# A change to a kernel

A Trainium2 kernel in raw Bass. Each change is traced through the code before it is run; then its result is given, and at the end why.

## The inputs

From the reference program:

~~~python
D_MODEL = 1024
BATCH = 1
SEQ = 256
DEPTH = 2
CHUNK = 64
N_META = 16
ROPE_THETA = 10000.0
EPS = 1e-6
A_HEADS = 4
A_DK = 128
A_DV = 128
A_CONV = 4
B_HEADS = 4
B_DH = 128
IDX_HEADS = 8
IDX_DIM = 64
TOPK_MAX = 256
TOPK_DIV = 4
Q_BLOCK = 64
D_FF = 2816
FFN_CONV = 3
A_WIDTH = A_HEADS * A_DV
B_WIDTH = B_HEADS * B_DH
IN_SPLITS = (A_HEADS * A_DK, A_HEADS * A_DK, A_WIDTH, A_WIDTH, A_HEADS, A_HEADS,
             B_WIDTH, B_DH, B_DH, IDX_HEADS * IDX_DIM, IDX_DIM, IDX_HEADS)
IN_COLS = sum(IN_SPLITS)
SPLIT_POINTS = tuple(int(c) for c in np.cumsum(IN_SPLITS)[:-1])
BLOCK = 128
A_HEADS_2 = 8
A_HEAD_DIM = 64
A_WIDTH_2 = A_HEADS_2 * A_HEAD_DIM
DILATED = ((128, 1), (512, 4), (2048, 16))
B_WIDTH_2 = D_MODEL - A_WIDTH_2
SCONV_WIDTH = 3
IN_SPLITS_2 = (A_WIDTH_2, A_WIDTH_2, A_WIDTH_2, B_WIDTH_2, B_WIDTH_2, B_WIDTH_2)
IN_WIDTH = sum(IN_SPLITS_2)
RET_HEADS = 4
RET_KDIM = D_MODEL // RET_HEADS
RET_VDIM = 2 * D_MODEL // RET_HEADS
RET_CHUNK = 128
def setup_inputs(seed=0):
    out = dict(first_inputs(seed))
    for name, value in second_inputs(seed + 1).items():
        if name != "x":
            out[name + "_2"] = value
    return out
def setup_inputs(seed=0):
    import zlib
    import numpy as np
    out = dict(_drawn_inputs(seed))
    spreads = {}
    factors = {'a_out_norm': 3.113,
     'q_norm': 5.896,
     'k_norm': 7.864,
     'even_q_gain_2': 8.0,
     'even_k_gain_2': 8.0,
     'odd_norm_2': 3.732,
     'ret_gn_gain_2': 7.271,
     'ffn_norm_2': 3.486}
    for name, (base, spread) in spreads.items():
        noise = np.random.default_rng([zlib.crc32(name.encode()), seed]).standard_normal(out[name].shape)
        drawn = base * np.exp(spread * noise) if base else spread * noise
        out[name] = __import__('jax').numpy.asarray(drawn.astype(out[name].dtype))
    for name, factor in factors.items():
        out[name] = (out[name] * factor).astype(out[name].dtype)
    return out
~~~

## The kernel

This version passes the check below. Parts that the changes do not touch are left out, as marked.

~~~python
import math
from contextlib import ExitStack
import numpy as np
import concourse.bass as bass
from concourse import mybir
F32 = mybir.dt.float32
F32R = mybir.dt.float32r
ACT = mybir.ActivationFunctionType
ALU = mybir.AluOpType
AX = mybir.AxisListType.X
ds = bass.ds
P = 128
D = 1024
DC = D // P
DEPTH = 2
SEQ = 256
META = 16
# ... lines 18 to 31 left out
TB = [(0, META), (META, P), (META + P, P)]
KEYS = [at + n for at, n in TB]
UPPER = (4, 5, 6)
# ... lines 35 to 39 left out
M_IN, M_GATE, M_BRANCH, M_OUT, M_UP, M_DOWN, M_LAYER = 0, 7, 11, 13, 15, 26, 32
R_IN, R_GATE, R_BRANCH, R_OUT, R_UP, R_DOWN, R_LAYER = 0, 7, 11, 13, 15, 26, 28
# ... lines 42 to 55 left out
    parts, at = [], {}
    def put(name, a):
        at[name] = sum(x.shape[1] for x in parts)
# ... lines 59 to 124 left out
    def wait(self, n=None):
        self.eng.wait_ge(self.sem, self.base + (self.n if n is None else n))
JOBS = (
    ["ms1", "ssq", "ssk", "ta", "sik", "gc", "tv"]
# ... lines 129 to 137 left out
IX_HEADS = (
# ... lines 139 to 148 left out
PER = {
# ... lines 150 to 152 left out
    "conv": 12, "silu": 3, "sq_heads": 2, "sq_att": 1, "sq_ik": 1, "rn": 2, "roots": 2, "stored_q": 16, "roots_q": 16, "stored_k": 16, "roots_k": 16, "qk_unit": 2, "att_unit": 3,
    "sp_in": 1, "sp_ln": 1, "gt": 2, "eg": 4, "dec": 3, "kdx": 1, "qe": 1,
    "rates_out": 3 * 16, "rates_in": 3 * 16, "rates_exp": 1, "rope_cos": 4, "rope_sin": 4, "swapped": 2 * 4 * 16, "keys_crossed": 2 * 16, "queries_crossed": 2 * 16, "rope": 4, "score": 6, "ml": 2 * len(UPPER), "mt_out": 3 * 16, "mt_in": 3 * 16, "solved": 1, "bt_out": 2 * 16, "b_out": 3 * 16, "x_back": 2 * 16, "a_back": 3 * 16,
    "nmx": 3, "soft": 2, "pn": 3, "ob_h": 3, "sqo": 3, "rno": 4, "oa": 4, "oa_h": 4, "oa_l": 4,
    "gates": 12, "y": 8, "yh": 4, "yl": 4,
# ... lines 158 to 164 stand in the diff
def bf(ap, axis, shape):
    return ap.unsqueeze(axis).to_broadcast(shape)
def build(nc, a, places, out):
    ctx = ExitStack()
    consts_at1, consts_at2, n1, n2 = places
    with ctx:
        sem = {name: ctx.enter_context(nc.semaphore(name)) for name in PER if name not in ("panel_in", "lin_read")}
# ... lines 172 to 174 left out
        lin_read = [ctx.enter_context(nc.semaphore(f"lin_read{i}")) for i in range(4)]
        aux_full = [ctx.enter_context(nc.semaphore(f"aux_full{i}")) for i in range(4)]
        aux_read = [ctx.enter_context(nc.semaphore(f"aux_read{i}")) for i in range(4)]
        lin = [ctx.enter_context(nc.psum_tensor(f"lin{i}", [P, 512], F32)) for i in range(4)]
# ... lines 179 to 181 left out
        def tile(name, shape, at, dt=F32):
# ... lines 183 to 199 left out
        ident, ones = const("ident", P), const("ones", P)
        eps_col, lnq_col = const("cols", 1), c1[:, consts_at1["cols"] + 1:consts_at1["cols"] + 2]
        one_col = c1[:, consts_at1["cols"] + 2:consts_at1["cols"] + 3]
        rawT, o = tile("rawT", [P, 24, T], arena)
# ... lines 204 to 228 left out
        bvT, iab_at = tile("bvT", [P, T], x_at)
# ... lines 230 to 275 left out
        S, _ = tile("S", [P, 4, P], mixer_tail + 4 * DC * T)
        Pm, _ = tile("Pm", [P, 4, T], mt_at)
# ... lines 278 to 287 left out
        PT, pt_end = tile("PT", [P, 3, 4 * P], mixer_tail)
# ... lines 289 to 295 left out
        ikr, o = tile("ikr", [P, T], o)
        vtok, o = tile("vtok", [P, 3, P], o)
# ... lines 298 to 335 left out
        raw8, e_at = tile("raw8", [P, 8, SEQ], arena)
        vtk, e_at = tile("vtk", [P, 2, 512], e_at)
# ... lines 338 to 341 left out
        PTe, e_at = tile("PTe", [P, 2, 8 * P], e_at)
        PTe0, _ = tile("PTe0", [P, 8 * P], e_at)
# ... lines 344 to 395 left out
        def tok(b):
            return slice(TB[b][0], TB[b][0] + TB[b][1])
        def cdyn(x, width=1):
            return ds(x, width)
        def full(name, l, it=0):
            b, n, step = PLACE[name]
            return aux_full[b], l * AUX_PER[b] + n + it * step
# ... lines 403 to 405 left out
        def bank(name):
            return aux[PLACE[name][0]]
        def emptied(name):
            return aux_read[PLACE[name][0]]
        def filled(name):
            return aux_full[PLACE[name][0]]
# ... lines 412 to 423 left out
        def split_lo(dve, m, s, n=PANEL):
            dve.wait_ge(sem["panel_done"], 2 * m + s + 1)
            for h in range(2):
                ks = slice(4 * h, 4 * h + 4)
                dve.wait_ge(sem["whi"], 4 * m + 2 * s + h + 1)
                nc.vector.tensor_tensor(wL[:, s, ks, 0:n], stage[:, s, ks, 0:n], wH[:, s, ks, 0:n].bitcast(F32), ALU.subtract).then_inc(sem["wlo"], 1)
        def multiply(pe, m, s, rnd, groups, width, start=True, stop=True, banks=lin, late=None, behind_first=False, rows_=P):
# ... lines 431 to 447 left out
        def multiply_first(pe, m, rnd, groups, width, hi_ready, lo_ready, at_once=False):
# ... lines 449 to 471 left out
        def multiply_raw(pe, m, rnd, groups, width, g, mean_square=None, squares=None):
# ... lines 473 to 531 left out
        def _(sp):
# ... lines 533 to 549 left out
            def layer(l):
                m0, r0 = l * M_LAYER, l * R_LAYER
# ... lines 552 to 690 left out
        def _(pool):
# ... lines 692 to 727 left out
            pool.wait_ge(sem["nl"], DEPTH * PER["nl"])
# ... lines 729 to 738 left out
        def _(pe):
            def begin(name, l, it=0):
                b, n, step = PLACE[name]
                if n > 1:
                    pe.wait_ge(aux_read[b], l * AUX_PER[b] + n - 1 + it * step)
                return aux[b]
            def mm(o_, l_, r_, start=True, stop=True):
                return nc.tensor.matmul(o_, l_, r_, start=start, stop=stop)
# ... lines 747 to 753 left out
            def mean_square(name, l, which, ts):
# ... lines 755 to 759 left out
                t.then_inc(filled(name), 1)
            def layer(l):
                m0, r0 = l * M_LAYER, l * R_LAYER
                ts, w_ts = kept(l), count(kept(l))
                us, w_us = finished(l), count(finished(l))
                if l == 0:
# ... lines 766 to 775 left out
                    squares(3).then_inc(filled("ms1"), 1)
# ... lines 777 to 780 left out
                def w_in(i, s):
                    cols = slice(META if i == 3 else 0, T)
                    multiply(pe, m0 + i, s, r0 + i, halves(s, nH[:, :, cols], nL[:, :, cols]), count(cols))
                multiply_second(pe, m0 + 1, r0 + 1, halves(0, nH, nL), T,
# ... lines 785 to 789 left out
                multiply(pe, m0 + 5, 0, r0 + 5, [(0, slice(0, NARROW), [(k, nH[:, k, :], nL[:, k, :]) for k in range(DC)])], T, rows_=NARROW)
                pe.wait_ge(sem["sq_heads"], at("sq_heads", l, 2))
                def head_squares(name, x):
                    ps = begin(name, l)
                    for h in range(4):
                        t = mm(ps[32 * h:32 * h + 32, 0:T], ones[:, 0:32], x[:, h, :])
                    t.then_inc(filled(name), 1)
                def turned(name, x, p0, n, there):
                    ps = begin(name, l)
                    pe.wait_ge(*there)
                    for b in range(3):
                        t = nc.tensor.transpose(ps[0:TB[b][1], b * n:(b + 1) * n], x[p0:p0 + n, tok(b)], ident[p0:p0 + n, p0:p0 + n])
                    t.then_inc(filled(name), 1)
                head_squares("ssq", sqh[:, 0:4])
                head_squares("ssk", sqh[:, 4:8])
                turned("ta", iab, IDX_DIM, 16, (sem["iab"], at("iab", l, 1)))
                pe.wait_ge(sem["sq_ik"], at("sq_ik", l, 1))
                mm(begin("sik", l)[:, 0:T], ones, sq_ik[:, :]).then_inc(filled("sik"), 1)
                w_in(5, 1)
                pe.wait_ge(sem["tables_in"], 32)
                pe.wait_ge(sem["gt"], at("gt", l, 1))
                ps = begin("gc", l)
                for b in (1, 2, 0):
# ... lines 813 to 819 stand in the diff
                def decays(b):
                    n = TB[b][1]
                    ps = begin(f"gb{b}", l)
                    if b == 0:
                        pe.wait_ge(sem["gt"], at("gt", l, 2))
                        mm(ps[:, 0:4 * n], ones[0:n, :], gtri0.rearrange("p h c -> p (h c)")).then_inc(filled("gb0"), 1)
# ... lines 826 to 828 left out
                    t.then_inc(filled(f"gb{b}"), 1)
                def keys_and_queries(b):
                    n = TB[b][1]
                    pe.wait_ge(sem["qk_unit"], at("qk_unit", l, 2))
                    for name, off in ((f"kk{b}", 4), (f"qk{b}", 0)):
                        ps = begin(name, l)
                        for h in range(4):
                            t = mm(ps[0:n, h * n:(h + 1) * n], cT[:, 4 + h, tok(b)], cT[:, off + h, tok(b)])
                        t.then_inc(filled(name), 1)
# ... lines 838 to 840 left out
                keys_and_queries(0)
                keys_and_queries(1)
                decays(2)
                keys_and_queries(2)
                w_in(6, 1)
                def index_products(j):
                    pe.wait_ge(sem["rope"], at("rope", l, 2))
                    w = (j + 1) * P
                    for e, heads in enumerate(IX_HEADS[j]):
                        name = f"ix{j}{e}"
                        ps = begin(name, l)
                        for n, h in enumerate(heads):
                            r = 64 * (h % 2)
                            t = mm(ps[:, n * w:(n + 1) * w], rawT[r:r + 64, 20 + h // 2, tok(j + 1)], ikr[r:r + 64, META:META + w])
                        t.then_inc(filled(name), 1)
                def below(level):
                    for b in (1, 2):
                        if level > UPPER[0]:
                            pe.wait_ge(*read(f"X{b}_{level - 1}", l))
                        else:
                            pe.wait_ge(sem["x_back"], at("x_back", l, 32))
                        pe.wait_ge(sem["ml"], at("ml", l, 2 * (level - UPPER[0]) + b))
                    name, last = f"Y_{level}", level == UPPER[-1]
                    ps = begin(name, l)
                    for h in range(4):
                        for b in (1, 2):
                            if last:
                                to, rows_ = ps[HALF:P, (4 * (b - 1) + h) * HALF:(4 * (b - 1) + h + 1) * HALF], slice(0, HALF)
                            else:
                                to, rows_ = ps[half_rows(b), h * HALF:(h + 1) * HALF], slice(0, P)
                            t = mm(to, ML[b][rows_, h, 0:HALF], first_halves(X[b], level)[rows_, h])
                    t.then_inc(filled(name), 1)
                    if last:
                        for b in (1, 2):
                            ps = begin(f"T{b}_{level}", l)
                            for h in range(4):
                                t = nc.tensor.transpose(ps[:, h * P:(h + 1) * P], X[b][:, h, :], ident)
                            t.then_inc(filled(f"T{b}_{level}"), 1)
                    elif level > UPPER[0]:
                        ps = begin(f"T_{level}", l)
                        for h in range(4):
                            for b in (1, 2):
                                for g in range(2):
                                    p0 = (b - 1) * HALF + 32 * g
                                    t = mm(ps[p0:p0 + 32, h * P:(h + 1) * P], X[b][:, h, 64 * g + 32:64 * g + 64], ident)
                        t.then_inc(filled(f"T_{level}"), 1)
                def joined(level):
                    pe.wait_ge(*read(f"Y_{level}", l))
                    if level < UPPER[-1]:
                        pe.wait_ge(*(read(f"T_{level}", l) if level > UPPER[0] else (sem["a_back"], at("a_back", l, 48))))
                        ps = [begin(f"X{b}_{level}", l) for b in (1, 2)]
                        for h in range(4):
                            for b in (1, 2):
                                t = mm(ps[b - 1][:, h * HALF:(h + 1) * HALF], late_rows[half_rows(b), h, :], Y[half_rows(b), 0, h, :])
                                if h == 3:
                                    t.then_inc(filled(f"X{b}_{level}"), 1)
                        return
                    for b in (1, 2):
# ... lines 899 to 902 left out
                        t.then_inc(filled(f"A{b}"), 1)
# ... lines 904 to 908 left out
                for h, name in enumerate([f"sbq{h}" for h in range(4)] + ["sbk"]):
                    mm(begin(name, l)[:, 0:T], ones, sq_att[:, h, :]).then_inc(filled(name), 1)
                below(4)
                for b in range(3):
                    n = TB[b][1]
                    for name, off in ((f"kt{b}", 4), (f"vt{b}", 8)):
# ... lines 915 to 919 left out
                        t.then_inc(filled(name), 1)
# ... lines 921 to 925 left out
                def scores(j):
                    if j == 0:
# ... lines 928 to 931 left out
                        t.then_inc(filled("s0"), 1)
                        return
                    for h in range(4):
                        name = f"s{'abcd'[h]}{j}"
                        mm(begin(name, l)[:, 0:KEYS[j]], rawT[:, 16 + h, tok(j)], bkr[:, 0:KEYS[j]]).then_inc(filled(name), 1)
                def state_seen(b):
# ... lines 938 to 941 left out
                    t.then_inc(filled(f"kS{b}"), 1)
                def new_values(b):
# ... lines 944 to 953 left out
                    t.then_inc(filled(f"vn{b}"), 1)
                def delta_out(b):
                    n = TB[b][1]
# ... lines 957 to 959 left out
                    ps = begin(f"o{b}", l)
                    for h in range(4):
                        if b:
                            mm(ps[:, h * n:(h + 1) * n], S[:, h, :], cT[:, h, tok(b)], True, False)
                        t = mm(ps[:, h * n:(h + 1) * n], vn[0:n, h, :], QD[b][:, h, :], b == 0, True)
                    t.then_inc(filled(f"o{b}"), 1)
                    if b < 2:
                        ps = begin(f"dS{b}", l)
                        for h in range(4):
                            t = mm(ps[:, h * P:(h + 1) * P], kd[0:n, b, h, :], vn[0:n, h, :])
                        t.then_inc(filled(f"dS{b}"), 1)
                def weights_turned(j):
                    pe.wait_ge(sem["pn"], at("pn", l, 1 + j))
                    if j == 0:
                        ps = begin("pt0", l)
                        stand(pe, "pe_stood")
                        for h in range(4):
                            t = nc.tensor.transpose(ps[0:META, h * META:(h + 1) * META], P0[:, h, :], ident[0:META, 0:META])
                        t.then_inc(filled("pt0"), 1)
                        return
                    for b in range(j + 1):
# ... lines 981 to 987 stand in the diff
                    ps = bank(f"pv{j}") if parts[0] else begin(f"pv{j}", l)
                    if j == 0:
                        pe.wait_ge(*read("pt0", l))
# ... lines 991 to 999 stand in the diff
                below(6)
                new_values(0)
                scores(0)
                gate(2, [1])
# ... lines 1004 to 1022 left out
                for h in range(4):
                    mm(begin(f"so{h}", l)[:, 0:T], ones, sqo[:, h, :]).then_inc(filled(f"so{h}"), 1)
# ... lines 1025 to 1027 left out
                with pe.Fori(0, 2) as i:
# ... lines 1029 to 1036 left out
                    for b in range(4):
                        pe.sem_inc(filled(f"br{b}"), 1)
# ... lines 1039 to 1060 left out
            L = DEPTH
# ... lines 1062 to 1076 left out
            def mean_square2(name, which):
                ps = begin(name, L)
                pe.wait_ge(*((sem["sq"], at("sq", L, 4)) if which == 1 else (sem["sq2"], 4 * (which - 1))))
# ... lines 1080 to 1082 left out
                t.then_inc(filled(name), 1)
# ... lines 1084 to 1087 left out
            def mlp2(name, which, m, r):
# ... lines 1089 to 1095 left out
                def down(i, p, chunks):
                    k0, n = DOWN_K[p % 3]
                    pe.wait_ge(sem["al2"], FC * (which // 2 - 1) + k0 + n)
                    multiply(pe, m + 11 + 3 * i + p // 2, p % 2, r + 11 + i,
                             [(2 * (p // 3) + c, slice(c * P, c * P + P), [(k, aH2[:, k0 + k, :], aL2[:, k0 + k, :]) for k in range(n)])
# ... lines 1101 to 1110 left out
                down(1, 5, (0,))
                down(1, 5, (1,))
            first_pair("ems", 1, M_E, R_E)
            pe.wait_ge(sem["nl2"], 4)
            def even(i, s):
                multiply(pe, M_E + i, s, R_E + i, halves(s, nH2, nL2), SEQ)
            def even_scores(j):
                keys = (j + 1) * P
                for e, heads in enumerate([(0, 2, 4, 6), (1, 3, 5, 7)] if j == 0 else [(0, 2), (1, 3), (4, 6), (5, 7)]):
                    name = f"e{j}{e}"
                    ps = begin(name, L)
                    for n, h in enumerate(heads):
                        r = 64 * (h % 2)
                        t = mm(ps[:, n * keys:(n + 1) * keys], raw8[r:r + 64, h // 2, j * P:j * P + P], raw8[r:r + 64, 4 + h // 2, 0:keys])
                    t.then_inc(filled(name), 1)
            def even_turned(j):
                pe.wait_ge(sem["epn"], 1 + j)
                src = Pe if j else Pe0
                for g in range(2):
                    for b in range(j + 1):
                        name = f"et{j}{g}" + (str(b) if j else "")
                        ps = begin(name, L)
                        for h in range(4):
                            t = nc.tensor.transpose(ps[:, h * P:(h + 1) * P], src[:, 4 * g + h, b * P:b * P + P], ident)
                        t.then_inc(filled(name), 1)
            def even_values(j):
                for name in ("et100", "et101", "et110", "et111") if j else ("et00", "et01"):
                    pe.wait_ge(*read(name, L))
                for b in range(4):
                    pe.wait_ge(lin_read[b], R_E + 5)
                ps = begin(f"ev{j}", L)
                for h in range(8):
                    r = 64 * (h % 2)
                    for b in range(j + 1):
                        t = mm(ps[r:r + 64, (h // 2) * P:(h // 2 + 1) * P], vtk[:, b, h * 64:h * 64 + 64], (PTe[:, b] if j else PTe0)[:, h * P:(h + 1) * P], b == 0, b == j)
                t.then_inc(filled(f"ev{j}"), 1)
            for s in range(2):
                even(1, s)
            even(2, 0)
            pe.wait_ge(sem["esq"], 2)
            for c in range(4):
                mm(begin(f"eq{c}", L)[:, :], const("half", P), sqe[:, 2 * c:2 * c + 2, :].rearrange("p c t -> p (c t)")).then_inc(filled(f"eq{c}"), 1)
            even(2, 1)
# ... lines 1154 to 1166 left out
            def branch_ready(pair):
                return read("ev1", L) if pair < 2 else (sem["eb_l"], pair - 1)
# ... lines 1169 to 1182 left out
            for h in range(4):
# ... lines 1184 to 1188 left out
                t.then_inc(filled(f"os{h}"), 1)
# ... lines 1190 to 1194 left out
            for h in range(4):
                pe.wait_ge(*read(f"os{h}", L))
                for e in range(2):
# ... lines 1198 to 1203 left out
                    t.then_inc(filled(name), 1)
            odd_g(0, 1)
            for h in range(4):
                pe.wait_ge(sem["osum"], h // 2 + 1)
                mm(begin(f"ow{h}", L)[:, 0:SEQ], ones, sq16[:, 4 * h, :]).then_inc(filled(f"ow{h}"), 1)
# ... lines 1209 to 1220 left out
        def _(act):
            own = Own(act, sem["act_own"])
            Exp, Ln, Copy, Square, Silu, Relu = ACT.Exp, ACT.Ln, ACT.Copy, ACT.Square, ACT.Silu, ACT.Relu
# ... lines 1224 to 1237 left out
            for pair in range(DC // 2):
# ... lines 1239 to 1242 left out
                if pair in (0, 3):
                    for q in ((0,) if pair == 0 else (1, 2, 3)):
                        square(q, slice(0, T)).then_inc(sem["sq"], 1)
# ... lines 1246 to 1251 left out
            def norm(l, which, name, ts, m):
                act.wait_ge(*full(name, l))
                f(rs[:, ts], bank(name)[:, 0:count(ts)], Ln, bias=eps_col, scale=1.0 / D).then_inc(emptied(name), 1)
# ... lines 1255 to 1257 left out
                for pair in range(DC // 2):
                    act.wait_ge(sem["n"], at("n", l, DC * (which - 1) + 2 * pair + 2))
                    f(nH[:, 2 * pair:2 * pair + 2, ts], nT[:, 2 * pair:2 * pair + 2, ts], Copy).then_inc(sem["nh"], 1)
            def layer(l):
# ... lines 1262 to 1266 left out
                m0, r0 = l * M_LAYER, l * R_LAYER
# ... lines 1268 to 1306 left out
                f(iab[IDX_DIM:NARROW, :], lin[0][IDX_DIM:NARROW, 0:T], Copy).then_inc(sem["iab"], 1)
# ... lines 1308 to 1311 left out
                def root_log(names, to, scale, h0=0):
                    for h, name in enumerate(names):
                        act.wait_ge(*full(name, l))
                        f(to[:, h0 + h, :], bank(name)[:, 0:T], Ln, bias=eps_col, scale=scale).then_inc(emptied(name), 1)
                def root(last, to, bias_, counter="rn"):
                    act.wait_ge(*read(last, l))
# ... lines 1318 to 1321 left out
                def turned(name, to, n):
                    act.wait_ge(*full(name, l))
                    own.done(f(to[0:META, 0, :], bank(name)[0:META, 0:n], Copy))
                    f(to[:, 1:3, :], bank(name)[:, n:3 * n].rearrange("p (b n) -> p b n", b=2), Copy).then_inc(emptied(name), 1)
                turned("ta", ab, 16)
# ... lines 1327 to 1335 left out
                for p0 in (0, IDX_DIM):
                    t = f(ikr[p0:p0 + IDX_DIM, :], lin[0][0:IDX_DIM, 0:T], Copy)
# ... lines 1338 to 1343 left out
                act.wait_ge(sem["panel_done"], 2 * (m0 + 5) + 4)
                for b, to in ((3, bvT), (2, bkr)):
                    f(to[:, :], lin[b][:, 0:T], Copy).then_inc(lin_read[b], 1)
                act.wait_ge(*full("gc", l))
                own.done(f(gcs[0:META, 0, :], bank("gc")[0:META, 0:4], Copy))
# ... lines 1349 to 1355 stand in the diff
                    n = TB[b][1]
                    act.wait_ge(*full(f"gb{b}", l))
                    act.wait_ge(sem["qk_unit"], at("qk_unit", l, 1))
                    f(eg[:, :, tok(b)], bank(f"gb{b}")[:, 0:4 * n].rearrange("p (h c) -> p h c", h=4), Exp).then_inc(sem["eg"], 1)
                    act.wait_ge(*read(f"gb{b}", l))
# ... lines 1361 to 1367 left out
                for b in range(2):
                    f(rawT[:, 16 + b:17 + b, :], lin[b][:, 0:T].unsqueeze(1), Copy).then_inc(lin_read[b], 1)
                w_in(6, lambda b: rawT[:, 16 + b:17 + b, :], slots=(1,))
# ... lines 1371 to 1374 left out
                def gate(i):
                    x = rawT[:, 4 * i:4 * i + 4, ts]
                    for b in range(4):
                        act.wait_ge(lin_read[b], r0 + R_GATE + i + 1)
# ... lines 1379 to 1383 left out
                def index_relu(j):
                    for e in range(len(IX_HEADS[j])):
                        name = f"ix{j}{e}"
                        act.wait_ge(*full(name, l))
                        if e >= 2:
                            act.wait_ge(sem["score"], at("score", l, e - 1))
                        f(rl[:, (2 * j + e) % 4, :], bank(name)[:, :], Relu).then_inc(emptied(name), 1)
                def inverse_read(name, to):
                    act.wait_ge(*full(name, l))
                    f(to, bank(name)[:, 0:4 * to.shape[2]].rearrange("p (h c) -> p h c", h=4), Copy).then_inc(emptied(name), 1)
                def below(level):
# ... lines 1395 to 1400 left out
                    act.wait_ge(*full(name, l))
                    f(Y[HALF:P], bank(name)[HALF:P, :].rearrange("p (b h c) -> p b h c", b=2, h=4), Copy).then_inc(emptied(name), 1)
# ... lines 1403 to 1405 left out
                for b in range(4):
                    act.wait_ge(lin_read[b], r0 + 7)
# ... lines 1408 to 1416 left out
                for b in range(3):
                    n = TB[b][1]
                    act.wait_ge(*full(f"vt{b}", l))
                    f(vt[0:n, b], bank(f"vt{b}")[0:n, :].rearrange("p (h d) -> p h d", h=4), Copy).then_inc(emptied(f"vt{b}"), 1)
# ... lines 1421 to 1425 left out
                def new_values(b):
                    n = TB[b][1]
                    act.wait_ge(*full(f"vn{b}", l))
                    f(vn[0:n], bank(f"vn{b}")[0:n, :].rearrange("p (h d) -> p h d", h=4), Copy).then_inc(emptied(f"vn{b}"), 1)
                def delta_out(b):
                    act.wait_ge(sem["qe"], at("qe", l, 1))
                    act.wait_ge(*full(f"o{b}", l))
                    ps = bank(f"o{b}")[:, 0:4 * TB[b][1]].rearrange("p (h c) -> p h c", h=4)
                    f(sqo[:, :, tok(b)], ps, Square).then_inc(sem["sqo"], 1)
                    f(oA[:, :, tok(b)], ps, Copy).then_inc(emptied(f"o{b}"), 1)
                def softmax(j):
                    n = P if j else META
                    act.wait_ge(sem["nmx"], at("nmx", l, 1 + j))
                    for h in range(4):
                        src, to = (Pm[:, h, 0:KEYS[j]], Pm[:, h, 0:KEYS[j]]) if j else (bank("s0")[0:META, h * META:(h + 1) * META], P0[:, h, :])
                        e = f(to, src, Exp, scale=P ** -0.5, bias=nmx[0:n, j, h:h + 1], accum_out=sm[0:n, j, h:h + 1])
# ... lines 1442 to 1448 stand in the diff
                def weighted_values(j):
                    act.wait_ge(*full(f"pv{j}", l))
                    f(oH[:, 4:8, tok(j)], bank(f"pv{j}")[:, 0:4 * TB[j][1]].rearrange("p (h c) -> p h c", h=4), Copy).then_inc(sem["ob_h"], 1)
                new_values(0)
# ... lines 1453 to 1471 left out
                for h in range(4):
                    act.wait_ge(*full(f"so{h}", l))
                    f(rno[:, h, :], bank(f"so{h}")[:, 0:T], Ln, bias=eps_col, scale=1.0 / P).then_inc(emptied(f"so{h}"), 1)
# ... lines 1475 to 1477 left out
                for h in range(4):
                    act.wait_ge(sem["oa"], at("oa", l, h + 1))
                    f(oH[:, h, :], zT[:, h, :], Copy).then_inc(sem["oa_h"], 1)
                gate_hi(3, [1])
                gate(3)
                with act.Fori(0, 2) as i:
                    for s in range(2):
# ... lines 1485 to 1487 left out
                        f(nH[:, two, ts], yT[:, two, ts], Copy).then_inc(sem["yh"], 1)
                with act.Fori(0, 2) as i:
                    for s in range(2):
                        split_hi(act, m0 + M_OUT + i + 1, s)
                        for c in range(2):
                            act.wait_ge(lin_read[2 * s + c], r0 + R_OUT + i + 1)
# ... lines 1494 to 1497 left out
                def up(i, first):
# ... lines 1499 to 1502 left out
                    for c in range(2):
# ... lines 1504 to 1506 left out
                        f(u[:, c, 0:w_us], x[:, w_ts - w_us:w_ts], Copy, scale=parL[:, ds(K_FCONV + 2 * FC + 2 * i + c, 1)]).then_inc(sem["tap"], 1)
# ... lines 1508 to 1511 left out
                    for c in range(2):
                        act.wait_ge(*((sem["xgs"], 2 * l + c + 1) if first else (lin_read[2 + c], r + 1)))
                        f(aH[:, ds(2 * i + c, 1), 0:w_us], av[:, c, 0:w_us].unsqueeze(1), Copy).then_inc(sem["ah"], 1)
# ... lines 1515 to 1518 left out
                with act.Fori(0, 2) as i:
                    for p in range(6):
                        split_hi(act, m0 + M_DOWN + 3 * i + p // 2 + 1, p % 2)
                        if p % 3 == 2:
                            for c in range(2):
                                act.wait_ge(lin_read[2 * (p // 3) + c], r0 + R_DOWN + i + 1)
# ... lines 1525 to 1532 left out
            L = DEPTH
# ... lines 1534 to 1537 left out
            def norm2(which, name, m):
                act.wait_ge(*full(name, L))
                f(rs[:, 0:SEQ], bank(name)[:, 0:SEQ], Ln, bias=eps_col, scale=1.0 / D).then_inc(emptied(name), 1)
                act.wait_ge(*read(name, L))
                f(rs[:, 0:SEQ], rs[:, 0:SEQ], Exp, scale=-0.5).then_inc(sem["rstd2"], 1)
                split_hi(act, m + 1, 0)
                for pair in range(DC // 2):
                    act.wait_ge(sem["n2"], DC * (which - 1) + 2 * pair + 2)
                    two = slice(2 * pair, 2 * pair + 2)
                    f(nH[:, two, 0:SEQ], nT2[:, two, :], Copy).then_inc(sem["nh2"], 1)
# ... lines 1548 to 1555 left out
            def mlp2(j, m, r, last):
# ... lines 1557 to 1560 left out
                def rounded(i):
                    for c in range(2):
                        act.wait_ge(sem["conv2"], j * FC + 2 * i + c + 1)
                        f(aH2[:, ds(2 * i + c, 1), :], av2[:, c, :].unsqueeze(1), Copy).then_inc(sem["ah2"], 1)
# ... lines 1565 to 1713 left out
        def _(dve):
# ... lines 1715 to 1746 left out
            def layer(l):
# ... lines 1748 to 1752 left out
                m0, r0 = l * M_LAYER, l * R_LAYER
# ... lines 1754 to 1796 left out
                def added(n, x, turned):
                    dve.wait_ge(sem["rope_cos"], at("rope_cos", l, n + 1))
                    dve.wait_ge(sem["rope_sin"], at("rope_sin", l, n + 1))
                    v.tensor_tensor(x, x, turned, ALU.add).then_inc(sem["rope"], 1)
# ... lines 1801 to 1830 left out
                def gate_lo(i, slots=(0, 1)):
                    for s in slots:
                        dve.wait_ge(sem["panel_done"], 2 * (m0 + M_GATE + i) + s + 3)
                        for c in range(2):
                            b = 2 * s + c
                            v.tensor_scalar(rawT[:, 4 * i + b, ts], lin[b][:, 0:w_ts], pc(K_BG + 4 * i + b), GATE_LEAST, ALU.add, ALU.max).then_inc(lin_read[b], 1)
# ... lines 1837 to 1840 left out
                def decay_logs(b):
                    n = TB[b][1]
                    ps = bank(f"gb{b}")
                    dve.wait_ge(*full(f"gb{b}", l))
# ... lines 1845 to 1847 left out
                    v.tensor_tensor(kdx[0:n, b, :], ps[0:n, n - 1:4 * n:n], gcs[0:n, b, :], ALU.subtract).then_inc(emptied(f"gb{b}"), 1)
# ... lines 1849 to 1852 left out
                def keys_and_queries(b):
                    n = TB[b][1]
                    dve.wait_ge(*full(f"kk{b}", l))
                    own.wait()
                    v.tensor_tensor(MT[b], bank(f"kk{b}")[0:n, 0:4 * n].rearrange("p (h c) -> p h c", h=4), decay[b], ALU.mult).then_inc(emptied(f"kk{b}"), 1)
                    dve.wait_ge(*full(f"qk{b}", l))
                    v.tensor_tensor(QD[b], bank(f"qk{b}")[0:n, 0:4 * n].rearrange("p (h c) -> p h c", h=4), decay[b], ALU.mult).then_inc(emptied(f"qk{b}"), 1)
                def masked(level):
                    for b in (1, 2):
                        if level > UPPER[0]:
                            dve.wait_ge(*full(f"Y_{level - 1}", l))
# ... lines 1864 to 1892 left out
                def index_scores(j):
                    wide = (j + 1) * P
                    for e, heads in enumerate(IX_HEADS[j]):
                        dve.wait_ge(*read(f"ix{j}{e}", l))
# ... lines 1897 to 1924 left out
                def joined(level):
                    for b in (1, 2):
                        name, x = f"X{b}_{level}", first_halves(X[b], level)
                        dve.wait_ge(*full(name, l))
                        v.tensor_tensor(x, x, bank(name)[:, 0:4 * HALF].rearrange("p (h g n) -> p h g n", h=4, n=1 << level), ALU.subtract).then_inc(emptied(name), 1)
                def keys_decayed():
                    dve.wait_ge(sem["kdx"], at("kdx", l, 1))
                    for b in range(3):
                        n = TB[b][1]
                        dve.wait_ge(*full(f"kt{b}", l))
                        v.tensor_tensor(kd[0:n, b], bank(f"kt{b}")[0:n, :].rearrange("p (h d) -> p h d", h=4), bf(kdx[0:n, b, :], 2, [n, 4, P]), ALU.mult).then_inc(emptied(f"kt{b}"), 1)
                seen = []
                queries, keys = rawT[:, 16:20, :], bkr[:, :].unsqueeze(1)
                if l == 0:
                    dve.wait_ge(sem["scratch"], 4 * 16)
                decay_logs(0)
                decays(0)
                decay_logs(1)
# ... lines 1943 to 1951 stand in the diff
                own.done(v.reciprocal(beta[:, :], beta[:, :]))
                decay_logs(2)
                decays(2)
                keys_and_queries(2)
                times_sin(1, "i", ik_s[:, :].unsqueeze(1), (sem["swapped"], at("swapped", l, 128)))
                added(1, ikr[:, :].unsqueeze(1), ik_s[:, :].unsqueeze(1))
                for b in range(3):
                    own.done(v.tensor_copy(sdec[:, b, :], eg[:, :, TB[b][0] + TB[b][1] - 1]))
# ... lines 1960 to 1970 left out
                v.scalar_tensor_tensor(rawT[:, 16:20, :], rawT[:, 16:20, :], pc(K_QN), rnb[:, 0:4, :], ALU.mult, ALU.mult).then_inc(sem["att_unit"], 1)
# ... lines 1972 to 1979 left out
                added(2, keys, bk_s[:, :].unsqueeze(1))
# ... lines 1981 to 1989 left out
                def greatest(j):
                    n = P if j else META
                    if j:
                        own.wait()
                        for h in range(4):
                            name = f"s{'abcd'[h]}{j}"
                            dve.wait_ge(*full(name, l))
                            v.tensor_tensor(Pm[:, h, 0:KEYS[j]], bank(name)[:, 0:KEYS[j]], bias[:, j - 1, 0:KEYS[j]], ALU.add).then_inc(emptied(name), 1)
                        dve.wait_ge(*read(f"sd{j}", l))
                        own.done(v.tensor_reduce(mx[:, j, :], Pm[:, :, 0:KEYS[j]], AX, ALU.max))
                    else:
                        dve.wait_ge(*full("s0", l))
# ... lines 2002 to 2004 left out
                def inverse_ready(b):
                    dve.wait_ge(*full(f"A{b}", l))
                    x = A[b][0:HALF, :, HALF:P]
                    v.tensor_tensor(x, x, bank(f"A{b}")[0:HALF, 0:4 * HALF].rearrange("p (h c) -> p h c", h=4), ALU.subtract).then_inc(emptied(f"A{b}"), 1)
# ... lines 2009 to 2022 left out
                def out_lo(j):
                    dve.wait_ge(sem["ob_h"], at("ob_h", l, 1 + j))
                    v.tensor_tensor(oL[:, 4:8, tok(j)], bank(f"pv{j}")[:, 0:4 * TB[j][1]].rearrange("p (h c) -> p h c", h=4),
                                    oH[:, 4:8, tok(j)].bitcast(F32), ALU.subtract).then_inc(emptied(f"pv{j}"), 1)
                def state(b):
                    ps = bank(f"dS{b}")
                    dve.wait_ge(*full(f"dS{b}", l))
                    if b == 0:
                        v.tensor_copy(S[:, :, :], ps[:, :].rearrange("p (h d) -> p h d", h=4)).then_inc(emptied("dS0"), 1)
# ... lines 2032 to 2034 left out
                    ins.then_inc(emptied(f"dS{b}"), 1)
                def unseen_values(b):
                    ps = bank(f"kS{b}")
                    dve.wait_ge(*full(f"kS{b}", l))
                    for h in range(4):
                        ins = v.scalar_tensor_tensor(R[:, h, :], ps[:, h * P:(h + 1) * P], egt[:, b, h:h + 1], vt[:, b, h, :], ALU.mult, ALU.add)
                    ins.then_inc(emptied(f"kS{b}"), 1)
# ... lines 2042 to 2082 left out
                with dve.Fori(0, 2) as i:
                    for s in range(2):
                        dve.wait_ge(sem["panel_done"], 2 * (m0 + M_BRANCH + i) + s + 3)
                        banks = [bank(f"br{b}") if s else lin[b] for b in range(4)]
                        free = [emptied(f"br{b}") if s else lin_read[b] for b in range(4)]
                        for c in range(2):
                            q = 4 * i + 2 * s + c
                            v.tensor_tensor(yT[:, ds(q, 1), ts], banks[2 + c][:, 0:w_ts].unsqueeze(1), rawT[:, ds(q, 1), ts], ALU.mult).then_inc(free[2 + c], 1)
                            v.tensor_tensor(ytmp[:, c, ts].unsqueeze(1), banks[c][:, 0:w_ts].unsqueeze(1), rawT[:, ds(8 + q, 1), ts], ALU.mult).then_inc(free[c], 1)
                        for c in range(2):
                            q = 4 * i + 2 * s + c
                            dve.wait_ge(*(read(f"br{c}", l, i) if s else (lin_read[c], r0 + R_BRANCH + i + 1)))
# ... lines 2095 to 2175 left out
            L = DEPTH
# ... lines 2177 to 2267 left out
            def even_greatest(j):
                keys, x = (j + 1) * P, Pe if j else Pe0
# ... lines 2270 to 2280 left out
            def even_summed(j):
                keys, x = (j + 1) * P, (Pe if j else Pe0)[:, :, :]
# ... lines 2283 to 2499 left out
~~~

## The check

Each version is built for the chip and then run in the instruction-level simulator with its race detector on. The run must end, and the outputs must be finite and agree with the reference within bounds. A version can fail by a data race, a semaphore race, a deadlock, NaN or inf, wrong values, a read of memory that it has not written, or a refusal by the build. The simulator fills memory that was never written with NaN and refuses most reads of bytes that still belong to an earlier tile.

## Change 1, to the kernel above

~~~diff
--- before.py
+++ after.py
@@ -158,7 +158,7 @@
     "tap": 2 * 11, "gate_silu": 2 * 11, "ah": 2 * 11, "al": 2 * 11,
     "act_own": 0, "dve_own": 0,
 }
-PER["act_own"] = 4
+PER["act_own"] = 3
 PER["dve_own"] = 158
 SECOND = ("xh", "xl", "sqs", "xg", "xgs", "ufirst", "c2_in", "sq2", "rstd2", "n2", "nh2", "nl2", "raw2", "esq", "ern", "eunit", "enmx", "esoft", "epn", "eob_h", "egh", "econv",
           "eb_h", "eb_l", "oraw", "orot", "osc", "osq", "osum", "ovar", "ogate", "og_h", "og_l", "tap2", "silu2", "conv2", "ah2", "al2")
@@ -813,7 +813,13 @@
                     n = TB[b][1]
                     t = mm(ps[0:n, 4 * b:4 * b + 4], const("upto", n, n), gg[0:n, b, :])
                 t.then_inc(filled("gc"), 1)
-                turned("tv", bvT, 0, P, (lin_read[3], r0 + 6))
+                pe.wait_ge(lin_read[3], r0 + 6)
+                ps = begin("tv", l)
+                for h in range(4):
+                    mm(ps[32 * h:32 * h + 32, 0:P], bvT[:, 0:32], ident)
+                for b in (1, 2):
+                    t = nc.tensor.transpose(ps[:, b * P:(b + 1) * P], bvT[:, tok(b)], ident)
+                t.then_inc(filled("tv"), 1)
                 def gate(i, slots=(0, 1)):
                     for s in slots:
                         multiply(pe, m0 + M_GATE + i, s, r0 + R_GATE + i, halves(s, nH[:, :, ts], nL[:, :, ts]), w_ts)
@@ -981,7 +987,10 @@
                         name = f"pt{b}_{j}"
                         ps = begin(name, l)
                         for h in range(4):
-                            t = nc.tensor.transpose(ps[0:TB[b][1], h * P:(h + 1) * P], Pm[:, h, tok(b)], ident)
+                            if b == 0:
+                                t = mm(ps[32 * h:32 * h + 32, 0:P], Pm[:, h, 0:32], ident)
+                            else:
+                                t = nc.tensor.transpose(ps[:, h * P:(h + 1) * P], Pm[:, h, tok(b)], ident)
                         t.then_inc(filled(name), 1)
                 def weighted_values(j, parts=None):
                     parts = parts or tuple(range(j + 1))
@@ -991,9 +1000,13 @@
                         mm(ps[:, 0:4 * META], vtok[0:META, 0, :], PT[0:META, 0, 0:4 * META]).then_inc(filled("pv0"), 1)
                         return
                     for b in parts:
-                        n = TB[b][1]
                         pe.wait_ge(*read(f"pt{b}_{j}", l))
-                        t = mm(ps[:, :], vtok[0:n, b, :], PT[0:n, b, :], b == 0, b == j)
+                        if b == 0:
+                            for h in range(4):
+                                few = slice(32 * h, 32 * h + META)
+                                mm(ps[:, h * P:(h + 1) * P], vtok[few, 0, :], PT[few, 0, 0:P], True, False)
+                        else:
+                            t = mm(ps[:, :], vtok[:, b, :], PT[:, b, :], False, b == j)
                     if parts[-1] == j:
                         t.then_inc(filled(f"pv{j}"), 1)
                 gate(2, [0])
@@ -1349,7 +1362,8 @@
                 f(gcs[:, 1:3, :], bank("gc")[:, 4:12].rearrange("p (b h) -> p b h", b=2), Copy).then_inc(emptied("gc"), 1)
                 act.wait_ge(*read("gc", l))
                 f(egt[:, :, :], gcs[:, :, :], Exp).then_inc(sem["eg"], 1)
-                turned("tv", vtok, P)
+                act.wait_ge(*full("tv", l))
+                f(vtok[:, :, :], bank("tv")[:, 0:3 * P].rearrange("p (b n) -> p b n", b=3), Copy).then_inc(emptied("tv"), 1)
                 act.wait_ge(sem["rates_in"], at("rates_in", l, 48))
                 f(beta[:, :], beta[:, :], Exp, scale=-1.0).then_inc(sem["rates_exp"], 1)
                 def decays(b):
@@ -1442,7 +1456,7 @@
                     e.then_inc(sem["soft"] if j else emptied("s0"), 1)
                 def weights_turned(j):
                     for b in range(j + 1):
-                        n, w = TB[b][1], 4 * TB[j][1]
+                        n, w = (P, P if b == 0 else 4 * P) if j else (META, 4 * META)
                         name = f"pt{b}_{j}" if j else "pt0"
                         act.wait_ge(*full(name, l))
                         f(PT[0:n, b, 0:w], bank(name)[0:n, 0:w], Copy).then_inc(emptied(name), 1)
@@ -1943,9 +1957,9 @@
                 decays(1)
                 dve.wait_ge(sem["rn"], at("rn", l, 1))
                 v.scalar_tensor_tensor(ikr[:, :], ikr[:, :], pc(K_IN), rni[:, 0, :], ALU.mult, ALU.mult).then_inc(sem["att_unit"], 1)
-                split_lo(dve, m0 + 6, 1)
                 keys_and_queries(0)
                 keys_and_queries(1)
+                split_lo(dve, m0 + 6, 1)
                 dve.wait_ge(sem["rates_exp"], at("rates_exp", l, 1))
                 own.done(v.tensor_scalar(beta[:, :], beta[:, :], 1.0, None, ALU.add))
                 own.wait()
~~~

### Trace

1. The diff, in order.
 - `PER["act_own"]` goes from 4 to 3, changing the per-layer base of ACT's own semaphore.
 - PE, "tv": `turned("tv", bvT, ...)` becomes four `mm` into `ps[32h:32h+32, 0:P]` from `bvT[:, 0:32]`, plus two transposes into columns 128:384. It waits on `lin_read[3]` and increments `filled("tv")`.
 - PE, `weights_turned`: for j of 1 or 2 and b = 0, four `mm` into rows 32h:32h+32, columns 0:128, from `Pm[:, h, 0:32]`.
 - PE, `weighted_values`: for b = 0, four `mm` on partitions 32h:32h+16 into columns h*128:(h+1)*128, start True, stop False. For b >= 1, one `mm` over 512 columns with start False.
 - ACT: `vtok` is filled by one copy of [128, 3, 128].
 - ACT, `weights_turned`: for j > 0 and b = 0, the copy is [128, 128] instead of [16, 512].
 - DVE: `split_lo(dve, m0 + 6, 1)` moves after `keys_and_queries(0)` and `(1)`.

2. The ACT count. Printed `own.done` calls are one in `turned("ta", ...)`, one for `gcs` and one in `turned("tv", ...)`. The constant 4 implies a fourth among left-out lines. The new "tv" path has a single copy carrying `emptied("tv")` and no `own.done`, so one increment goes and 4 - 1 = 3 matches. Explicit `own.wait(n)` calls after it, if any, are left out.

3. The "tv" product. `mm(o, l, r)` gives l.T @ r. With l = `bvT[:, 0:32]` ([128, 32]) and r = `ident`, row 32h+m, column n receives bvT[n, m], which is token m, channel n. Tokens 0 to 15 are the meta tokens and 16 to 31 the first of block 1. Output starts 0, 32, 64 and 96 are legal column tiles, as `head_squares` already uses. Each start=True clears bits only in its own quadrant. The two transposes then clear the bank's bits, but nothing in "tv" accumulates, so the data stays. The last transpose carries the increment, and matmuls complete in program order. This bank is right.

4. Is everything that ACT now copies from "tv" written? Columns 0:128 have all four quadrants written. Columns 128:256 and 256:384 come from 128-row transposes of tokens 16:144 and 144:272. The copy reads columns 0:384 on 128 partitions, all covered. `vtok` is declared `[P, 3, P]`, so the write is in bounds. Whether another tile's live data sits in partitions 16 to 127 of its first block depends on left-out layout lines.

5. `weights_turned` for j = 1, b = 0. Row 32h+m, column n receives Pm[n, h, m]: key m, query n, head h. `Pm` is [P, 4, 272] with at least `KEYS[1]` = 144 keys filled, so 0:32 is inside. `pe.wait_ge(sem["pn"], ...)` orders it. ACT copies `bank[0:128, 0:128]` into `PT[0:128, 0, 0:128]`, fully written. For j = 0, n = 16 and w = 64, as before (4 * 16). The shapes and waits close.

6. Operands of the new b = 0 values. For h = 2, `few` = 64:80, `vtok[64:80, 0, :]` holds meta tokens 0 to 15 and `PT[64:80, 0, 0:128]` holds head 2's weights for those keys. Contraction is 16, output [128, 128] in columns 256:384. Starts 0/32/64/96 are legal row tiles. Rows 80 to 95, holding block 1's tokens, are excluded. The arithmetic of each product alone is right.

7. Does each head's partial survive until b = 1 adds to it? The four calls share one bank, `ps = begin(f"pv{j}", l)`, of 512 fp32 columns, and each output covers all four quadrants. Each is issued with `True, False`. The Trainium skill's PSUM page says that a start matmul clears the written-bits of the whole 2 KiB bank over the quadrants it touches, not only of its columns; the data stays.
 - h = 0: bits cleared on 0:512, then set on 0:128.
 - h = 1: bits cleared on 0:512, then set on 128:256; columns 0:128 keep data with bits clear.
 - h = 2: only 256:384 set.
 - h = 3: only 384:512 set.

8. The next matmul on that bank is b = 1: `mm(ps[:, :], vtok[:, b, :], PT[:, b, :], False, b == j)`. Without start, an element with a clear bit is overwritten and one with a set bit is added to. Columns 0:384 (heads 0, 1, 2) are overwritten, losing the 16 meta keys' contribution. Columns 384:512 (head 3) accumulate correctly. For j = 2, b = 2 then adds onto all 512 columns, since b = 1 set every bit, so the loss remains. The old line used a single 512-column matmul with `b == 0` as start, so its bits were all set before b = 1. By contrast, `delta_out` finishes each head's group before opening the next, so its clears harm nothing.

9. Is the loss large? The softmax weights in `Pm` are normalised over all keys, meta included. Heads 0 to 2 of tokens 16 to 271 lose the products for 16 keys. That result goes through `oH[:, 4:8, tok(j)]` and `oL` into the branch product, in both layers. `k_norm` and `q_norm` are scaled by 7.864 and 5.896, so the softmax can be peaked, and many queries should put real weight on a meta key. The values stay finite.

10. A second concern on the same lines. The four b = 0 matmuls sit in row tiles 0, 32, 64 and 96 and write one bank with no wait between them. The TensorE and PSUM pages of the Trainium skill say that matmuls in distinct row groups run concurrently and that different row tiles must not access one bank at the same time; colliding raises an error. `even_scores` groups heads by parity, so `r = 64 * (h % 2)` keeps one row tile per bank, and `joined` uses separate banks `X1` and `X2`. The new code breaks that separation, which is a real hazard on silicon. Whether the race detector treats same-queue TensorE writes as unordered is not shown.

11. The moved `split_lo(dve, m0 + 6, 1)`. It waits for `panel_done` and `whi`, and increments `wlo`, which `w_in(6, 1)` on PE consumes. PE issues `keys_and_queries(0)`, `(1)`, `decays(2)` and `keys_and_queries(2)` before `w_in(6, 1)`. The products DVE now handles first, kk0, qk0, kk1 and qk1, precede that call on PE, and their `qk_unit` wait is met earlier on DVE unless a left-out line says otherwise. No cycle appears. `keys_and_queries` calls `own.wait()`, whose target is the count of previous `own.done`; `split_lo` has none, so the count is unchanged.

12. Weighing. Copies, counts and the DVE move close on the printed lines. The cleared written-bits in `pv1` and `pv2` are certain on every schedule, and the simulator follows those bits, so finite wrong attention output is expected at the comparison. The row-tile bank conflict would be met at the same instructions, and earlier, if the detector reports it; it is the main alternative. The forecast is wrong values.

Verdict before the run: it gives wrong values (chance of passing: 5 in 100).

### Result

The version failed with a data race.

~~~text
PsumBankConflict: PSUM bank conflict (core 0): PE WRITE(aux1) and the earlier PE WRITE(aux1) both use PSUM bank 5, partitions 0-31, and nothing orders them: the earlier instruction is PE instruction #1232 and engine PE is only synchronized with PE instructions through #1218. PSUM collision: two Tensor Engine matmuls from different row tiles (stationary operands at SBUF partitions 0 and 32, tiling mode 32x128) write the same PSUM bank quadrant (partitions 0-127 and 0-127) without ordering. The PE array runs different row tiles of one tiling mode concurrently; on trn2 this is NRT error 1004 (PSUM_COLLISION) at 4 or more fp32 columns per matmul and silently wrong sums at 1-2 columns.
Prior Instruction I-3249 :  PE Matmult wait:S[aux_read1]>=15 out=[dt.float32@aux1_set:[[512, 128], [1, 128]]] in=[dt.float32@PT_111_set:[[1536, 16], [1, 128]], dt.float32@vtok_117_set:[[384, 16], [1, 128]]] start_tensor_calc=True stop_tensor_calc=False tile_size=(32, 128) tile_position=(0, 0) 
Current Instruction I-3250 :  PE Matmult out=[dt.float32@aux1_set+128:[[512, 128], [1, 128]]] in=[dt.float32@PT_111_set+49152:[[1536, 16], [1, 128]], dt.float32@vtok_117_set+12288:[[384, 16], [1, 128]]] start_tensor_calc=True stop_tensor_calc=False tile_size=(32, 128) tile_position=(32, 0) 
~~~

## Trying a fix

Step 10 found it: #1232 (I-3249, row tile 0) and I-3250 (row tile 32) both write aux1, bank 5, without order; later heads repeat this. One repair is completion waits between heads, plus one start for the whole bank, since the fault of steps 7 and 8 would otherwise remain.

~~~diff
--- before.py
+++ after.py
@@ -160,4 +160,5 @@
 }
 PER["act_own"] = 3
+PER["value_rows"] = 8
 PER["dve_own"] = 158
 SECOND = ("xh", "xl", "sqs", "xg", "xgs", "ufirst", "c2_in", "sq2", "rstd2", "n2", "nh2", "nl2", "raw2", "esq", "ern", "eunit", "enmx", "esoft", "epn", "eob_h", "egh", "econv",
@@ -1005,5 +1006,6 @@
                             for h in range(4):
                                 few = slice(32 * h, 32 * h + META)
-                                mm(ps[:, h * P:(h + 1) * P], vtok[few, 0, :], PT[few, 0, 0:P], True, False)
+                                mm(ps[:, h * P:(h + 1) * P], vtok[few, 0, :], PT[few, 0, 0:P], h == 0, False).then_inc(sem["value_rows"], 1)
+                                pe.wait_ge(sem["value_rows"], at("value_rows", l, 4 * (j - 1) + h + 1))
                         else:
                             t = mm(ps[:, :], vtok[:, b, :], PT[:, b, :], False, b == j)
~~~

Each row tile now completes before the next product into its bank. Only head 0 clears the bits; heads 1 to 3 overwrite clear columns and set them, so block 1 adds everywhere. Eight increments per layer match two calls of four heads. Remaining risks are a left-out use of `PER`, the semaphore total, and a layout overlap in the widened blocks of `vtok` and `PT` that the first stop hid. A pass is likelier than not. Chance of passing: 77 in 100.

The patched version passed the check.

The pass confirms that four waited row-tile products per call, with one start, satisfy the check. That cures the fault and keeps the split by head; the four products now run one after another. Waits are not the only repair: a separate PSUM bank for each row tile would also avoid the collision, but the four parts would then have to be brought together in another way. The wait after head 3 may be more order than needed. The start change was not tested alone, and the patched version was not run on a chip. Eight increments per layer rest on left-out calls of `weighted_values`. No other printed place needs mending.

## Why change 1 failed

The rule, in the message and on the PSUM page of the Trainium skill, is that different row tiles of one tiling mode must not write one bank × quadrant unordered. Disjoint columns and program order on PE do not satisfy it. Before the change, the meta keys took one matmul at row tile 0 for all heads. A chip would be harmed: both sources give error 1004 from 4 fp32 columns, and each matmul here writes 128.

The trace in hindsight. Step 12 went wrong. It ranked "finite wrong attention output" first and kept the bank conflict as "the main alternative". Step 10 had found the exact pair, but stopped at "Whether the race detector treats same-queue TensorE writes as unordered is not shown". It did not join two facts at hand: the check runs a race detector, and the PSUM rule, which step 10 itself states, makes these unordered TensorE writes from different row tiles into one bank a collision. The collision arises between the first and second matmul of the loop, while the lost bits of step 8 spoil the sums only at b = 1. By order of meeting them, the conflict leads.

Steps 7 and 8 describe a second fault that the rule on written-bits supports: heads 0 to 2 lose their meta-key part. No run showed it, since the check stopped earlier. The patched version does not have it, because `h == 0` leaves one start in the bank and heads 1 to 3 overwrite and set clear bits, so every bit is set before b = 1.

To carry over. When matmuls take their operands from different start partitions, such as 0, 32, 64 and 96, and so use different row tiles of one tiling mode, check that no two of those row tiles write the same PSUM bank × quadrant unless the later write waits for the earlier one to complete. Disjoint columns and PE program order do not make it safe.
